# Trunk block with RWKV, mLSTM and retention mixing plus gated feed-forward

A Trainium2 kernel in Tile, and a series of changes to it. Each change is traced through the code, then its result is given.

The kernel runs one trunk block over 1024 tokens in two halves of 512. Its first phase projects the inputs and computes RWKV, mLSTM and retention heads; its second phase does the gated feed-forward, with a Winograd-style product scheme. Generators such as `rwkv_prep`, `rwkv_inverse` and `attention` emit instructions, and `weave` interleaves them by a modelled clock and named signals. The operands of the large weight matmuls are split into a high and a low float32r part by ScalarE and VectorE, and `three` accumulates three products in PSUM. Tracked dependencies on tiles order the engines, and tags with a fixed number of slots, such as `t` with nine and `misc` with three, bound what is live.

## The inputs

The reference program's inputs, by name, type and shape:

~~~text
x: float32 [1, 1024, 1024]
w_in: float32 [1, 1024, 3976]
ln1_g: float32 [1, 1024]
ln2_g: float32 [1, 1024]
lnf_g: float32 [1024]
m_conv: float32 [1, 4, 512]
m_b_i: float32 [1, 4]
m_b_f: float32 [1, 4]
m_ln_g: float32 [1, 256]
rw_mu: float32 [1, 1408]
rw_w0: float32 [1, 384]
rw_w_up: float32 [1, 64, 384]
rw_a0: float32 [1, 384]
rw_a_up: float32 [1, 64, 384]
rw_g_up: float32 [1, 128, 384]
rw_k_k: float32 [1, 384]
rw_k_a: float32 [1, 384]
rw_r_k: float32 [1, 384]
rw_ln_g: float32 [1, 384]
rw_ln_b: float32 [1, 384]
w_out: float32 [1, 1024, 1024]
w_gate: float32 [1, 1024, 2816]
w_up: float32 [1, 1024, 2816]
w_down: float32 [1, 2816, 1024]
~~~

## The kernel

This version passes the check below. Parts that the changes do not touch are left out, as marked.

~~~python
import math
from contextlib import ExitStack, nullcontext
from itertools import chain
import numpy as np
import concourse.bass as bass
import concourse.tile as tile
from concourse import mybir
from concourse._compat import with_exitstack
F32 = mybir.dt.float32
F32R = mybir.dt.float32r
AF = mybir.ActivationFunctionType
ALU = mybir.AluOpType
AX = mybir.AxisListType
PSUM = bass.MemoryType.PSUM
DRAM = bass.MemoryType.DRAM
P = 128
T = 1024
D = 1024
HF = 512
KT = 8
DH = 64
NC64 = 16
D_FF = 2816
FT = D_FF // P
EDEC = math.exp(-0.5)
M_INIT = -1e30
RMS_EPS = 1e-6
VEC = {}
# ... lines 29 to 35 left out
NVEC = _n
CST = {}
# ... lines 38 to 44 left out
NCST = _n
@with_exitstack
def trunk_kernel(ctx: ExitStack, tc: tile.TileContext, a: dict, out: bass.AP):
    nc = tc.nc
    V, S, G, PE, SY = nc.vector, nc.scalar, nc.gpsimd, nc.tensor, nc.sync
    const = ctx.enter_context(tc.tile_pool(name="const", bufs=1))
    act = ctx.enter_context(tc.tile_pool(name="act", bufs=4))
    dram = ctx.enter_context(tc.tile_pool(name="dram", bufs=1, space=DRAM))
    WRAW, WHL = 3, 4
    wp = ctx.enter_context(tc.tile_pool(name="wp", bufs=1))
    ev = ctx.enter_context(tc.tile_pool(name="ev", bufs=4))
    ps_a = ctx.enter_context(tc.tile_pool(name="ps_a", bufs=3, space=PSUM))
    ps_m = ctx.enter_context(tc.tile_pool(name="ps_m", bufs=3, space=PSUM))
    ps_c = ctx.enter_context(tc.tile_pool(name="ps_c", bufs=2, space=PSUM))
    def acc_tile():
        return ps_a.tile([P, HF], F32, name="acc", tag="acc")
    def misc_tile():
        return ps_m.tile([P, HF], F32, name="misc", tag="misc")
    def chain_tile():
        return ps_c.tile([P, HF], F32, name="chain", tag="chain")
    vec = const.tile([P, NVEC], F32, name="vec")
    SY.dma_start(out=vec, in_=a["vec"])
    def vc(name, i=0):
        lo = VEC[name][0] + i
        return vec[:, lo:lo + 1]
    def cc(name):
        lo, hi = CST[name]
        return cst[:, lo:hi]
    def split_hi(hi, src, scale=1.0):
        S.activation(hi, src, AF.Copy, scale=scale)
    def split_lo(lo, src, hi, eng=None):
        (eng or V).tensor_tensor(lo, src, hi.bitcast(F32), ALU.subtract)
    queue = [SY]
    def w_tile(k, n, name, dtype, bufs):
        return wp.tile([P, 528], dtype, name=name, tag=name, bufs=bufs)[:, 0:k * n].rearrange("p (k c) -> p k c", k=k)
    def w_part(src):
        raw = w_tile(*src.shape[1:], "wraw", F32, WRAW)
        queue[0].dma_start(out=raw, in_=src)
        return raw
    def w_split(raw, eng=None):
        hi, lo = (w_tile(*raw.shape[1:], n, F32R, WHL) for n in ("whi", "wlo"))
        split_hi(hi, raw)
        split_lo(lo, raw, hi, eng)
        return [(hi[:, j, :], lo[:, j, :]) for j in range(hi.shape[1])]
    def split_parts(parts, eng=None):
        return [w for p in parts for w in w_split(p, eng)]
    def load_w(src, eng=None):
        return split_parts([w_part(src[:, k:k + 4]) for k in (0, 4)], eng)
    def three(ps, w, xh, xl, ks=range(KT)):
        for k in ks:
            hi, lo = w[k]
            PE.matmul(ps, lhsT=hi, rhs=xh[:, k, :], start=(k == 0), stop=False)
            PE.matmul(ps, lhsT=hi, rhs=xl[:, k, :], start=False, stop=False)
            dense[0] = PE.matmul(ps, lhsT=lo, rhs=xh[:, k, :], start=False, stop=(k == KT - 1)).ins
    clock, events = [10.0], {}
    def late(eng):
        return tc.issue_after(next(i for i in reversed(nc.cur_bb.bb.instructions) if i.engine == eng.engine))
    dense = [None]
    def alternate(*rows):
        prev = None
        for pair in zip(*rows):
            with nullcontext() if prev is None else tc.issue_after(prev):
                for mm in pair:
                    prev = mm().ins
    def signal(name, after=0.0):
        events[name] = clock[0] + after
    def weave(gens, sharing):
        live = [[0.0, None, g] for g in gens + sharing]
        holder = None
        while live:
            ready = [math.inf if (holder and s is not holder and s[2] in sharing) else
                     max(s[0], events.get(s[1], math.inf)) if s[1] else s[0] for s in live]
            clock[0] = max(clock[0], min(ready))
            s = next(s for s, r in zip(live, ready) if r <= clock[0])
            with nullcontext() if s[2] in sharing or dense[0] is None else tc.issue_after(dense[0]):
                got = next(s[2], None)
            if s is holder:
                holder = None
            if got is None:
                live.remove(s)
            elif isinstance(got, str):
                s[0], s[1] = clock[0], got
            else:
                clock[0] += got[0]
                s[0], s[1] = clock[0] + got[1], None
                if len(got) == 3:
                    holder = s
    QUARTERS = (range(0, 2), range(2, 4), range(4, 6), range(6, 8))
    PART, TOK = 6 * 0.23, 12 * 0.47e-3
    def rms_stats(pool, acc, ntt, tag, dst):
# ... lines 135 to 138 left out
        ms = pool.tile([P, KT], F32, name="ms", tag=f"ms{tag}")
# ... lines 140 to 146 left out
    ym_dram = [dram.tile([HF, 256], F32, name=f"ym_dram{h}", tag=f"ym_dram{h}") for h in two]
    yw_dram = [dram.tile([2, P, HF], F32, name=f"yw_dram{h}", tag=f"yw_dram{h}") for h in two]
    gate_dram = [dram.tile([6, P, HF], F32, name=f"gate_dram{h}", tag=f"gate_dram{h}") for h in two]
    add_dram = [dram.tile([3, P, HF], F32, name=f"add_dram{h}", tag=f"add_dram{h}") for h in two]
    mqk_dram = [dram.tile([4, P, HF], F32, name=f"mqk_dram{h}", tag=f"mqk_dram{h}") for h in two]
    v_dram = [dram.tile([HF, 2048], F32, name=f"v_dram{h}", tag=f"v_dram{h}") for h in two]
    GT = const.tile([P, 2, KT, 4], F32, name="GT")
    rstd = const.tile([P, KT], F32, name="rstd_x")
    rdec = const.tile([P, KT, 6], F32, name="rdec")
    rhalf = const.tile([P, KT], F32, name="rhalf")
    RS = const.tile([P, T], F32, name="RS")
    def rows_of(q):
        return slice(q * 64, (q + 1) * 64)
    big = ctx.enter_context(tc.tile_pool(name="big", bufs=2))
    ph1 = ctx.enter_context(ExitStack())
    sb = ph1.enter_context(tc.tile_pool(name="sb", bufs=1, reuse_waits="tile"))
    at = ph1.enter_context(tc.tile_pool(name="at", bufs=1, reuse_waits="tile"))
    NT = 9
    LAT, CHAIN, INV, ATT, NORM, MIX = (1.2, 1.6), 3.4, 28.0, 4.0, 4.0, 1.6
    def tmp(shape=None, name="t"):
        t = sb.tile([P, 520], F32, name=name, tag="t", bufs=NT)
        if shape is None:
            return t[:, 0:HF]
        n = int(np.prod(shape[1:]))
        v = t[:shape[0], 0:n]
        if len(shape) == 3:
            v = v.rearrange("p (a b) -> p a b", b=shape[2])
        return v
    def etmp(n=HF, name="e"):
        return ev.tile([P, 516], F32, name=name, tag="ev")[:, 0:n]
    xh, xl = zip(*([act.tile([P, KT, HF], F32R, name="act", tag="act") for _ in two] for _ in two))
    raw = [big.tile([P, KT, HF], F32, name="x_raw", tag="E") for _ in two]
    cst = const.tile([P, NCST], F32, name="cst")
# ... lines 180 to 191 left out
    first += [w_cm(2), [sb.tile([P, KT, P], F32, name="first_w", tag="kb")]]
# ... lines 193 to 196 left out
    neghalf = const.tile([P, 16], F32, name="neghalf")
    G.memset(neghalf, -0.5)
    ones1 = const.tile([P, 1], F32, name="ones1")
    S.activation(ones1, neghalf[:, 0:1], AF.Copy, scale=-2.0)
    omu = const.tile([P, 11], F32, name="omu")
    V.tensor_scalar(omu, vec[:, VEC["mu"][0]:VEC["mu"][1]], -1.0, 1.0, ALU.mult, ALU.add)
    hka = const.tile([P, 3], F32, name="hka")
    V.tensor_scalar(hka, vec[:, VEC["k_a"][0]:VEC["k_a"][1]], 0.5, None, ALU.mult)
    oka = const.tile([P, 3], F32, name="oka")
    V.tensor_scalar(oka, vec[:, VEC["k_a"][0]:VEC["k_a"][1]], -0.5, 1.0, ALU.mult, ALU.add)
    hw0 = const.tile([P, 3], F32, name="hw0")
    V.tensor_scalar(hw0, vec[:, VEC["w0"][0]:VEC["w0"][1]], 0.5, None, ALU.mult)
    ha0 = const.tile([P, 3], F32, name="ha0")
    V.tensor_scalar(ha0, vec[:, VEC["a0"][0]:VEC["a0"][1]], 0.5, None, ALU.mult)
    up = sb.tile([P, 384], F32, name="up", tag="up")
# ... lines 212 to 255 left out
    w_hi, w_lo = (sb.tile([P, KT, P], F32R, name="first_hl", tag="X", bufs=2) for _ in two)
# ... lines 257 to 275 left out
    carries = sb.tile([P, 11], F32, name="carry", tag="carry")
# ... lines 277 to 297 left out
    def rwkv_proj():
        rp = lambda: tmp((P, HF + 1), "rp")
        tiles = [shift_mix(0, rp, lambda: sb.tile([P, HF], F32, name="wa", tag="wa", bufs=2), take_wa)]
        for i in range(3):
            if i:
                yield f"taken{i - 1}"
            for n, j in (("r", 2), ("k", 5), ("v", 8)):
                def take(h, m, n=n, i=i):
                    rkv[n, i, h] = m
                    if n == "v":
                        signal(f"rkv{i}{h}", 1.5)
                tiles.append(shift_mix(j + i, rp, tmp, take))
            if i == 0:
                yield from proj(*tiles[:3], ws=first, between=x_steps())
                tiles = tiles[3:]
            for tile_ in tiles:
                yield from proj(tile_)
            tiles = []
    c3 = lambda z: z.rearrange("p (c t) -> p c t", t=64)
    hv, hv_E = {}, {}
    def rwkv_prep():
        for i in range(3):
            for h in range(2):
                yield f"rkv{i}{h}"
                if i:
                    yield f"chain{i - 1}{h}"
                yield from rwkv_half(i, h, *(rkv[n, i, h] for n in "rkv"))
    def rwkv_half(i, h, r, k, v):
        ch = slice(i * P, (i + 1) * P)
        pa = misc_tile()
        PE.matmul(pa, lhsT=up[64:128, ch], rhs=wa[h][64:128, :], start=True, stop=True)
        pw = misc_tile()
        PE.matmul(pw, lhsT=up[0:64, ch], rhs=wa[h][0:64, :], start=True, stop=True)
        th = tmp(name="th")
        S.activation(th, pa, AF.Tanh, scale=0.5, bias=ha0[:, i:i + 1])
        cs = sb.tile([P, HF], F32, name="cs", tag="cs")
        S.activation(cs, pw, AF.Tanh, scale=0.5, bias=hw0[:, i:i + 1])
        kk = tmp(name="kk")
        S.activation(kk, k, AF.Copy, scale=vc("k_k", i))
        t1 = tmp(name="t1")
        S.activation(t1, kk, AF.Square)
        pn = misc_tile()
        for t in range(4):
            PE.matmul(pn[:, 2 * t:2 * t + 2], lhsT=t1[:, t * P:(t + 1) * P], rhs=cc("ind"), start=True, stop=True)
        rn = sb.tile([P, 8], F32, name="rn", tag="rn")
        V.tensor_scalar(rn, pn[:, 0:8], 1e-24, None, ALU.max)
        G.tensor_tensor(rn, rn, neghalf[:, 0:8], ALU.pow)
        yield 2.6, 4.0
        S.activation(t1, th, AF.Identity, scale=hka[:, i:i + 1], bias=oka[:, i:i + 1])
        V.tensor_tensor(k, k, t1, ALU.mult)
        V.scalar_tensor_tensor(t1, in0=r, scalar=vc("r_k", i), in1=k, op0=ALU.mult, op1=ALU.mult)
        pb = misc_tile()
        PE.matmul(pb, lhsT=cc("bones"), rhs=t1, start=True, stop=True)
        V.tensor_tensor(t1, pb, v, ALU.mult)
        S.activation(t1, t1, AF.Identity, bias=vc("ln_b", i))
        SY.dma_start(out=add_dram[h][i], in_=t1)
        X = sb.tile([P, 8, 2, 64], F32, name="X", tag="X", bufs=2)
        pt = misc_tile()
        for t in range(4):
            PE.matmul(pt[:, t * P:(t + 1) * P], lhsT=v[:, t * P:(t + 1) * P], rhs=cc("center"), start=True, stop=True)
        p4 = pt.rearrange("p (t q d) -> p t q d", t=4, q=2)
        S.copy(out=X[64:128, 1::2, 0, :], in_=p4[64:128, :, 0, :])
        S.copy(out=X[0:64, 0::2, 1, :], in_=p4[0:64, :, 1, :])
        S.copy(out=X[64:128, 0::2, 0, :], in_=p4[0:64, :, 0, :])
        S.copy(out=X[0:64, 1::2, 1, :], in_=p4[64:128, :, 1, :])
        V.tensor_scalar(cs, cs, 0.5, 0.5, ALU.mult, ALU.add)
        for z in (slice(z, z + P) for z in range(0, HF, P)):
            V.tensor_tensor_scan(cs[:, z], data0=cc("reset"), data1=cs[:, z], initial=0.0, op0=ALU.mult, op1=ALU.add)
        er = tmp((P, 8, 65), "er")
        G.memset(er[:, :, 0:1], 1.0)
        S.activation(er[:, :, 1:65], c3(cs), AF.Exp, scale=-EDEC)
        ek = cs
        S.activation(ek, cs, AF.Exp, scale=EDEC)
        if h:
            signal(f"taken{i}", 3.0)
        yield 2.0, 6.0
        pe = misc_tile()
        for t in range(4):
            for q in range(2):
                PE.matmul(pe[rows_of(q), t * P:(t + 1) * P],
                          lhsT=rn[:, 2 * t + q:2 * t + q + 1].broadcast_to([P, 64]), rhs=ident,
                          start=True, stop=True)
# ... lines 380 to 382 left out
        E = big.tile([P, 8, 2, 256], F32, name="E", tag="E")
        kb = sb.tile([P, 8, 2, 64], F32, name="kb", tag="kb")
        for q in range(2):
            rows = rows_of(q)
            V.tensor_tensor(kb[rows, :, q, :], c3(th)[rows], c3(ek)[rows], ALU.mult)
            V.tensor_tensor(kb[rows, :, 1 - q, :], c3(k)[rows], c3(ek)[rows], ALU.mult)
            V.tensor_tensor(E[rows, :, q, 128:192], c3(kk)[rows], er[rows, :, 0:64], ALU.mult)
            G.tensor_tensor(E[rows, :, q, 192:256], c3(r)[rows], er[rows, :, 1:65], ALU.mult)
        yield 1.2, 7.0
        for c0 in range(0, 8, 4):
            grams = [misc_tile().rearrange("p (c x) -> p c x", c=4) for _ in two]
            gram = lambda q, c: PE.matmul(grams[q][:, c, :], lhsT=kb[rows_of(q), c0 + c, :, :].rearrange("p a t -> p (a t)"),
                                          rhs=E[rows_of(q), c0 + c, q, 128:256], start=True, stop=True)
            alternate(*([lambda q=q, c=c: gram(q, c) for c in range(4)] for q in two))
            for q, g4 in enumerate(grams):
                rows, orow = rows_of(q), rows_of(1 - q)
                cs4 = slice(c0, c0 + 4)
                msk = cc("mask_k").unsqueeze(1).broadcast_to([P, 4, 64])
                V.tensor_tensor(E[orow, cs4, q, 192:256], g4[rows, :, 0:64], msk[rows], ALU.mult)
                V.tensor_tensor(E[orow, cs4, q, 128:192], g4[orow, :, 0:64], msk[orow], ALU.mult)
                V.tensor_tensor(E[:, cs4, q, 64:128], g4[:, :, 64:128],
                                cc("mask_r").unsqueeze(1).broadcast_to([P, 4, 64]), ALU.mult)
        dl = sb.tile([P, 8], F32, name="dl", tag="dl", bufs=3)
        G.tensor_copy(dl, er[:, :, 64])
# ... lines 407 to 423 left out
    def rwkv_inverse_issue(i, h, E):
        ab_d = dram.tile([2, 2, 8, 32, 32], F32, name="ab_d", tag=f"ab_d{i}{h}")
# ... lines 426 to 429 left out
    def rwkv_inverse():
        for i in range(3):
            for h in range(2):
                yield f"ab{i}{h}"
                E, ab_d = hv_E[i, h]
                MN = sb.tile([P, 32, 32], F32, name="MN", tag="MN")
                R = sb.tile([P, 8, 32], F32, name="R", tag="R")
                SY.dma_start(out=MN, in_=ab_d.rearrange("b q c s t -> (b q c) (s t)").unsqueeze(0).broadcast_to([4, 32, 1024]))
                SY.dma_start(out=R, in_=ab_d.rearrange("b q c (j g) t -> g (b q c) j t", g=4))
                yield 0.0, 11.0
                mf = MN.rearrange("p s t -> p (s t)")
                tv = ev.tile([P, 516], F32, name="rt", tag="ev")[:, 0:480].rearrange("p (s t) -> p s t", t=32)
                with late(V):
                    V.tensor_tensor(tv, mf[:, 34:34 + 15 * 66:66].unsqueeze(2).broadcast_to([P, 15, 32]), MN[:, 2:31:2], ALU.mult)
                V.tensor_tensor(MN[:, 1:30:2], MN[:, 1:30:2], tv, ALU.add)
                for u in range(1, 31, 2):
                    n, w = (u + 4) // 4, 31 - u
                    tv = sb.tile([P, 256], F32, name="rt", tag="tq", bufs=2)[:, 0:2 * n * w].rearrange("p (s j t) -> p s j t", j=2, t=w)
                    V.tensor_tensor(tv, R[:, 0:n, u:u + 2].unsqueeze(3).broadcast_to([P, n, 2, w]),
                                    MN[:, u:u + 2, u + 1:32].unsqueeze(1).broadcast_to([P, n, 2, w]), ALU.mult)
                    for j in range(2):
                        V.tensor_tensor(R[:, 0:n, u + 1:32], R[:, 0:n, u + 1:32], tv[:, :, j], ALU.add)
                yield 0.0, INV
                r_d = dram.tile([2, 2, 8, 32, 32], F32, name="r_d", tag=f"r_d{i}{h}")
                rf = R.rearrange("p s t -> p (s t)")
                for g in range(4):
                    G.memset(rf[lane(g), g::36], 1.0)
                SY.dma_start(out=r_d.rearrange("b q c (j g) t -> g (b q c) j t", g=4), in_=R)
                T11, Q = (sb.tile([P, 8, 32], F32, name="tq", tag="tq", bufs=2) for _ in two)
                for q in range(2):
                    for b in range(2):
                        SY.dma_start(out=E[blk(q, b), :, q, col(b)], in_=r_d[b, q].rearrange("c s t -> s c t"))
                yield 0.0, 9.0
                for q in range(2):
                    with late(V):
                        V.transpose(out=T11[blk(q, 0)], in_=E[blk(q, 0), :, q, col(0)])
                yield 0.0, 1.5
                pqr = misc_tile()
                q3, r3 = (pqr[:, z:z + 256].rearrange("p (c t) -> p c t", c=8) for z in (0, 256))
                for c in range(8):
                    for q in range(2):
                        PE.matmul(q3[blk(q, 1), c, :], lhsT=E[blk(q, 0), c, q, col(1)], rhs=T11[blk(q, 0), c, :],
                                  start=True, stop=True)
                for q in range(2):
                    S.copy(out=Q[blk(q, 1)], in_=q3[blk(q, 1)])
                for c in range(8):
                    for q in range(2):
                        PE.matmul(r3[blk(q, 0), c, :], lhsT=Q[blk(q, 1), c, :], rhs=E[blk(q, 1), c, q, col(1)],
                                  start=True, stop=True)
                for q in range(2):
                    S.copy(out=E[blk(q, 0), :, q, col(1)], in_=r3[blk(q, 0)])
                signal(f"inv{i}{h}", 2.5)
                yield 1.7, 3.0
    def rwkv_chain():
        for i in range(3):
            yield from rwkv_chain_pair(i)
    def rwkv_chain_pair(i):
        st = None
        for h in range(2):
# ... lines 489 to 491 left out
            for c in range(8):
                if c == 7 and h == 0:
                    yield f"prep{i}1"
                if c % 4 == 0:
                    if len(yws) > 1:
                        yield f"out{len(yws) - 2}"
                    yw = sb.tile([P, 4, 64], F32, name="yw", tag="yw", bufs=2)
                    var = sb.tile([P, 4], F32, name="yvar", tag="yvar", bufs=2)
                first, last = h == 0 and c == 0, h == 1 and c == 7
                if first:
                    st = sb.tile([P, 64], F32, name="st", tag="st", bufs=2)
# ... lines 503 to 506 left out
                pm = sb.tile([P, 64], F32, name="pm", tag="pm", bufs=2)
# ... lines 508 to 529 left out
                if not last:
                    nX, n = (X, c + 1) if c < 7 else (hv[i, 1]["X"], 0)
                    nst = sb.tile([P, 64], F32, name="st", tag="st", bufs=2)
# ... lines 533 to 538 left out
                S.activation(sb.tile([P, 64], F32, name="ysq", tag="ysq"), chn[:, 192:256], AF.Square,
# ... lines 540 to 549 left out
    def rwkv_out():
        yield "gate"
        for i in range(3):
            for h in range(2):
                yield f"prep{i}{h}"
                for b in range(2):
                    n = 4 * i + 2 * h + b
                    sl = slice(b * 256, b * 256 + 256)
                    gate = lambda: sb.tile([P, 256], F32, name="gate", tag="gate", bufs=2)
                    add, ga = gate(), gate()
                    SY.dma_start(out=add, in_=add_dram[h][i][:, sl])
                    SY.dma_start(out=ga, in_=gate_dram[h][3 + i][:, sl])
                    gl = gate()
                    SY.dma_start(out=gl, in_=gate_dram[h][i][:, sl])
                    yield f"yw{n}"
                    if i == 2:
                        yield f"proj{h}"
                    yw = yws[n]
                    pt = misc_tile()[:, 0:256]
                    for c in range(4):
                        for q in range(2):
                            o = rows_of(1 - q)
                            PE.matmul(pt[rows_of(q), c * 64:(c + 1) * 64], lhsT=yw[o, c, :], rhs=ident[o, o], start=True, stop=True)
                    signal(f"out{n}", 0.5)
                    with late(G):
                        G.tensor_tensor(add, add, ga, ALU.mult)
                    V.tensor_tensor(gl, gl, pt, ALU.mult)
                    V.tensor_tensor(gl, gl, add, ALU.add)
                    if i < 2:
                        SY.dma_start(out=yw_dram[h][i][:, sl], in_=gl)
                    else:
                        yh, yl = yT[h]
                        split_hi(yh[:, 7, sl], gl)
                        split_lo(yl[:, 7, sl], gl, yh[:, 7, sl])
                    yield 0.7, 0.0
    def rwkv_gate():
        gup = a_tile("gup")
        SY.dma_start(out=gup, in_=a["g_up"])
        def take(h, s):
            S.activation(s, s, AF.Tanh, scale=0.5)
            V.tensor_scalar(s, s, 0.5, 0.5, ALU.mult, ALU.add)
            for i in range(3):
                pg = misc_tile()
                PE.matmul(pg, lhsT=gup[:, i * P:(i + 1) * P], rhs=s, start=True, stop=True)
                for w in range(2):
                    g = etmp(name="g")
                    S.activation(g, pg, AF.Copy, scale=1.0 if w else vc("ln_g", i))
                    SY.dma_start(out=gate_dram[h][3 * w + i], in_=g)
# ... lines 598 to 600 left out
    def mlstm_proj(j):
        carry = sb.tile([P, 3], F32, name="carry3", tag="carry3", bufs=2)
# ... lines 603 to 622 left out
    def tok_proj(g, ts=range(KT)):
# ... lines 624 to 628 left out
        for part in [w_part(a[f"w_tm{g}"][:, k:k + 2]) for k in range(0, KT, 2)]:
            if nv:
                heads = part[:, :, 0:64 * nv].rearrange("p k (h d) -> p k h d", d=64)
                mean = sb.tile([P, 2, nv], F32, name="wmean", tag="wmean", bufs=2)
# ... lines 633 to 636 left out
        for t in ts:
# ... lines 638 to 640 left out
            if g in (2, 3, 4):
                rot = at.tile([P, P], F32, name="rot", tag="rot", bufs=2)
# ... lines 643 to 679 left out
    def a_tile(name, n=384, parts=P):
        return at.tile([P, 384], F32, name=name, tag="a", bufs=11)[0:parts, 0:n]
    def mlstm_gates():
# ... lines 683 to 697 left out
        bl_d = dram.tile([2, 32], F32, name="bl_d", tag="bl_d")
        SY.dma_start(out=bl_d[0].unsqueeze(1), in_=t1[:, P - 1:P])
        SY.dma_start(out=bl_d[1].unsqueeze(1), in_=gf[:, P - 1:P])
        m2 = at.tile([4, 2, 8], F32, name="m2", tag="m2")
        for w in range(2):
            SY.dma_start(out=m2[:, w], in_=bl_d[w].rearrange("(c h) -> h c", h=4))
        mp = at.tile([4, 9], F32, name="mp4", tag="mp4")
# ... lines 705 to 707 left out
        mp_d = dram.tile([32], F32, name="mp_d", tag="mp_d")
        SY.dma_start(out=mp_d.rearrange("(c h) -> h c", h=4), in_=mp[:, 0:8])
        mpl = at.tile([32, 1], F32, name="mpl", tag="mpl")
# ... lines 711 to 713 left out
        ng = at.tile([32, 1], F32, name="ngl", tag="ngl")
        V.tensor_scalar(ng, t1[:, P - 1:P], -1.0, None, ALU.mult)
        g_d = dram.tile([32, P], F32, name="g_d", tag="g_d")
# ... lines 717 to 722 left out
        dec = at.tile([32, 1], F32, name="dec", tag="dec")
        S.activation(dec, mpl, AF.Exp, bias=ng)
        d_d = dram.tile([32], F32, name="d_d", tag="d_d")
        SY.dma_start(out=d_d.unsqueeze(1), in_=dec)
        decr = at.tile([P, 8, 2], F32, name="decr", tag="decr")
        dfull = at.tile([P, 32], F32, name="dfull", tag="dfull")
# ... lines 729 to 732 left out
        tok = at.tile([P, 4, 8, 4], F32, name="gtok", tag="gtok")
# ... lines 734 to 738 left out
    CS, RR = {}, {}
    def head_norm(y, n, eps, sq, gate):
        S.activation(sq, y, AF.Square)
        var = sb.tile([P, 8], F32, name="var", tag="var", bufs=2)[:, 0:n]
# ... lines 743 to 751 left out
    def mlstm_load(c):
# ... lines 753 to 756 left out
        MV = a_tile("MV", 260).rearrange("p (h d) -> p h d", h=4)
# ... lines 758 to 768 left out
    def mlstm_exps(c, ws):
        for q, w in enumerate(ws):
            for p in range(2):
                hd = 2 * p + q
                S.activation(w[:, p, :], w[:, p, :], AF.Exp, scale=-1.0, bias=mg["gs"][:, c, hd:hd + 1])
    def mlstm_chunk(c, qT, kT, MV, ws):
        h2, sl = chunk_of(c)
        og = a_tile("og", 256)
        SY.dma_start(out=og, in_=v_dram[h2][sl, 256:512])
        hh = a_tile("hh", 260).rearrange("p (h d) -> p h d", h=4)
        scores = [misc_tile() for _ in two]
        for p in range(2):
            for q, pss in enumerate(scores):
                rows = rows_of(q)
                PE.matmul(pss[:, p * P:(p + 1) * P], lhsT=kT[rows, p, :], rhs=qT[rows, p, :], start=True, stop=True)
        for q, pss in enumerate(scores):
            rows = rows_of(q)
            V.scalar_tensor_tensor(ws[q], in0=pss[:, 0:256].rearrange("p (a b) -> p a b", a=2), scalar=0.125, in1=ws[q],
                                   op0=ALU.mult, op1=ALU.mult)
            po = misc_tile()
            p4 = po[:, 0:260].rearrange("p (w a e) -> p w a e", w=2, a=2)
            if c:
                for p in range(2):
                    PE.matmul(p4[:, 1, p, :], lhsT=qT[rows, p, :], rhs=CS["t"][rows, p, :], start=True, stop=True)
            for p in range(2):
                PE.matmul(p4[:, 0, p, :], lhsT=ws[q][:, p, :], rhs=MV[:, 2 * p + q, :], start=True, stop=True)
            dst = hh[:, q::2, :]
            if c:
                V.tensor_tensor(dst, p4[:, 1], mg["iw"][:, c, q::2].unsqueeze(2).broadcast_to([P, 2, 65]), ALU.mult)
                V.tensor_tensor(dst, dst, p4[:, 0], ALU.add)
            else:
                V.tensor_copy(dst, p4[:, 0])
        if c < KT - 1:
            pk = misc_tile()
            for p in range(2):
                PE.transpose(out=pk[:, p * P:(p + 1) * P], in_=kT[:, p, :], identity=ident)
            ks = a_tile("mks", 256).rearrange("p (h d) -> p h d", d=64)
            V.tensor_tensor(ks, pk[:, 0:256].rearrange("p (h d) -> p h d", d=64),
                            mg["sw"][:, c, :].unsqueeze(2).broadcast_to([P, 4, 64]), ALU.mult)
# ... lines 808 to 812 left out
            nw = at.tile([P, 2, 65], F32, name="CS", tag="CS", bufs=2)
# ... lines 814 to 821 left out
    def mlstm_finish(c, hh, og):
        h2, sl = chunk_of(c)
        y = hh[:, :, 0:64]
        dn = at.tile([P, 4], F32, name="dn", tag="dn", bufs=2)
# ... lines 826 to 830 left out
        SY.dma_start(out=ym_dram[h2][sl].rearrange("p (h d) -> p h d", d=64), in_=y)
    def ret_load(c):
        h2, sl = chunk_of(c)
        tiles = []
# ... lines 835 to 839 left out
    def ret_chunk(c, qt, kt, RV):
        h2, sl = chunk_of(c)
        qkT = []
        for z in (qt, kt):
            pk = misc_tile()
            for p in range(3):
                PE.transpose(out=pk[:, p * P:(p + 1) * P], in_=z[:, p * P:(p + 1) * P], identity=ident)
            zT = a_tile("rT").rearrange("p (k t) -> p k t", k=3)
            S.copy(out=zT, in_=pk[:, 0:384].rearrange("p (k t) -> p k t", k=3))
            qkT.append(zT)
        qT, kT = qkT
        y = a_tile("ry").rearrange("p (h d) -> p h d", d=64)
        scores = [misc_tile() for _ in two]
        for p in range(3):
            for q, pss in enumerate(scores):
                rows = rows_of(q)
                PE.matmul(pss[:, p * P:(p + 1) * P], lhsT=kT[rows, p, :], rhs=qT[rows, p, :], start=True, stop=True)
        for q, pss in enumerate(scores):
            rows = rows_of(q)
            sw = a_tile("rsw").rearrange("p (a t) -> p a t", a=3)
            V.scalar_tensor_tensor(sw, in0=cc("causal").unsqueeze(1).broadcast_to([P, 3, P]), scalar=1.0,
                                   in1=pss[:, 0:384].rearrange("p (a j) -> p a j", a=3), op0=ALU.is_lt, op1=ALU.mult)
            po = misc_tile()
            p3 = po[:, 0:192].rearrange("p (a e) -> p a e", a=3)
            if c:
                for p in range(3):
                    PE.matmul(p3[:, p, :], lhsT=qT[rows, p, :], rhs=RR["t"][rows, p, :], start=(p == 0), stop=False,
                              skip_group_check=True)
            for p in range(3):
                hd = 2 * p + q
                PE.matmul(p3[:, p, :], lhsT=sw[:, p, :], rhs=RV[:, hd * 64:hd * 64 + 64], start=(c == 0), stop=True,
                          skip_group_check=True)
            V.tensor_tensor(y[:, q::2, :], p3, cc("qdec")[:, q::2].unsqueeze(2).broadcast_to([P, 3, 64]), ALU.mult)
        if c < KT - 1:
            pr = misc_tile()
            p3 = pr[:, 0:192].rearrange("p (a e) -> p a e", a=3)
            for p in range(3):
                for q in range(2):
                    hd = slice((2 * p + q) * 64, (2 * p + q) * 64 + 64)
                    PE.matmul(p3[rows_of(q), p, :], lhsT=kt[:, hd], rhs=RV[:, hd], start=True, stop=True)
            nw = at.tile([P, 3, 64], F32, name="RR", tag="RR", bufs=2)
            if c:
                V.tensor_tensor(nw, p3, RR["t"], ALU.add)
                V.tensor_tensor(nw, nw, cc("cdec").unsqueeze(2).broadcast_to([P, 3, 64]), ALU.mult)
            else:
                V.tensor_tensor(nw, p3, cc("cdec").unsqueeze(2).broadcast_to([P, 3, 64]), ALU.mult)
            RR["t"] = nw
        return (y,)
    def ret_finish(c, y):
        h2, sl = chunk_of(c)
        rg = a_tile("rg").rearrange("p (h d) -> p h d", d=64)
        SY.dma_start(out=rg, in_=v_dram[h2][sl, 1664:2048].rearrange("p (h d) -> p h d", d=64))
        head_norm(y, 6, 1e-5, a_tile("ysq").rearrange("p (h d) -> p h d", d=64), rg)
    def ret_store(c, y):
        h2, sl = chunk_of(c)
        yh, yl = yT[h2]
# ... lines 896 to 902 left out
    x2_dram = [dram.tile([KT, P, HF], F32, name=f"x2_dram{h}", tag=f"x2_dram{h}") for h in two]
    def norms():
        for h in range(2):
            yield f"mlstm{h}"
            yield f"proj{h}"
            yh, yl = yT[h]
            for t in range(0, 4, 2):
                ym = tmp((P, 2, 256), "ym")
                SY.dma_start(out=ym, in_=ym_dram[h][t * P:(t + 2) * P].rearrange("(t p) c -> p t c", p=P))
                yield 0.0, 4.0
                for k in range(2):
                    pt = misc_tile()[:, 0:256]
                    for j in range(2):
                        PE.transpose(out=pt[:, j * P:(j + 1) * P], in_=ym[:, j, k * P:(k + 1) * P], identity=ident)
                    sl = slice(t * P, (t + 2) * P)
                    S.activation(yh[:, k, sl], pt, AF.Copy, scale=vc("m_ln_g", k))
                    V.scalar_tensor_tensor(yl[:, k, sl], in0=pt, scalar=vc("m_ln_g", k), in1=yh[:, k, sl].bitcast(F32),
                                           op0=ALU.mult, op1=ALU.subtract)
                yield 0.4, MIX
            for i in range(2):
                yield f"out{4 * i + 2 * h + 1}"
                yw = tmp(name="ywt")
                SY.dma_start(out=yw, in_=yw_dram[h][i])
                yield 0.0, 3.0
                with late(S):
                    split_hi(yh[:, 5 + i], yw)
                split_lo(yl[:, 5 + i], yw, yh[:, 5 + i])
            yield f"out{9 + 2 * h}"
            yield f"ret{h}"
            signal(f"normed{h}", 2.0)
# ... lines 933 to 955 left out
    def load_residual(h):
        x2.append(big.tile([P, KT, HF], F32, name=f"x2_{h}", tag="E"))
        for d in range(KT):
            SY.dma_start(out=x2[h][:, d, :], in_=a["xT"][:, d, h * HF:(h + 1) * HF])
    def out_proj():
        yield "normed0"
        load_residual(0)
        for d in range(KT):
            w = load_w(a["w_out"][d])
            for n, _ in enumerate(out_tile(0, d, w)):
                if n < 3:
                    yield PART, 0.0, True
            yield PART, 0.0
        yield "normed1"
    def second_norm(h, after=1):
        for _ in range(after):
            yield
        rs = const.tile([P, 4], F32, name=f"rs{h}", tag=f"rs{h}")
# ... lines 974 to 979 left out
    def fillers():
        yield from rwkv_gate()
        yield from tok_proj(0)
        for j in range(4):
            yield from mlstm_proj(j)
        gates = mlstm_gates()
        next(gates)
        for n, got in enumerate(tok_proj(1)):
            yield got
            if n in (5, 11):
                next(gates, None)
        signal("qkv_m", 5.0)
        for g in range(2, 5):
            yield from tok_proj(g)
        for h in range(2):
            for g in range(5, 8):
                yield from tok_proj(g, range(4 * h, 4 * h + 4))
                if g == 6:
                    signal(f"qkv_r{h}", 5.0)
            yT.append([act.tile([P, KT, HF], F32R, name="act", tag="act") for _ in two])
            signal(f"proj{h}", 5.0)
    def attention():
        def weigh(t, args):
            if len(args) == 4:
                with late(G):
                    mlstm_weights(t, args[-1])
        def exps(t, args):
            if len(args) == 4:
                with late(S):
                    mlstm_exps(t, args[-1])
        mlstm = ("mlstm", 4.2, mlstm_load, mlstm_chunk, mlstm_finish, None)
        ret = ("ret", 5.0, ret_load, ret_chunk, ret_finish, ret_store)
        for (name, cost, load, chunk, finish, store), start, ts in (
            (mlstm, "qkv_m", range(KT)), (ret, "qkv_r0", range(4)), (ret, "qkv_r1", range(4, KT)),
        ):
            yield start
            args, before = load(ts.start), None
            yield 0.0, 6.0
            weigh(ts.start, args)
            yield 0.0, 2.0
            exps(ts.start, args)
            for t in ts:
                y = chunk(t, *args)
                if t < ts.stop - 1:
                    args = load(t + 1)
                yield cost, ATT
                if t < ts.stop - 1:
                    weigh(t + 1, args)
                if store and before:
                    yield f"proj{t // 4}"
                    store(t - 1, *before)
                    yield 0.4, 0.0
                finish(t, *y)
                yield 0.0, NORM
                if t < ts.stop - 1:
                    exps(t + 1, args)
                before = y
                if t % 4 == 3:
                    if store:
                        yield 0.0, ATT
                        store(t, *y)
                        yield 0.4, 0.0
                    before = None
                    signal(f"{name}{t // 4}", 3.0)
    queue[0] = S
    weave([rwkv_chain(), rwkv_inverse(), rwkv_prep(), rwkv_out(), norms(), attention()],
          [rwkv_proj(), fillers(), out_proj()])
    queue[0] = SY
    ph1.close()
    with ExitStack() as ph3:
        sb = ph3.enter_context(tc.tile_pool(name="sb3", bufs=1, reuse_waits="tile"))
        act2 = ph3.enter_context(tc.tile_pool(name="act2", bufs=3, reuse_waits="tile"))
        NPRE, AHEAD = 1, 3
        op = {}
        def act2_tile():
            return act2.tile([P, KT, HF], F32R, name="act2", tag="act2")
        def split(n, ks, src):
            hi, lo = op[n]
            split_hi(hi[:, ks, :], src)
            split_lo(lo[:, ks, :], src, hi[:, ks, :])
        def first_half():
            z0 = x2[0]
# ... lines 1062 to 1090 left out
        a_dram = [dram.tile([P, FT, HF], F32, name=f"a_dram{h}", tag=f"a_dram{h}") for h in two]
        pre, direct = {}, {}
        DIRECT = range(FT - 4, FT)
        raws = (a["w_gate"], a["w_up"])
        state, silus = {}, []
        def wino(j, m):
            raw = {}
            def load():
                r = sb.tile([P, 4, HF], F32, name="rg", tag="rg", bufs=2)
# ... lines 1100 to 1104 left out
            def sums():
                a11, a12, a21, a22 = (raw[z] for z in (11, 12, 21, 22))
                s1 = raw["s1"] = etmp(name="s1") if first == 1 else sb.tile([P, HF], F32, name="s1x", tag="s1x", bufs=2)
# ... lines 1108 to 1148 left out
            def mult(n, w):
                if n == order[0]:
                    if m == 0:
                        st["work"] = big.tile([P, KT, HF], F32, name="work", tag="E")
# ... lines 1153 to 1196 left out
        GROUPS = (slice(0, 8), slice(8, 16), slice(16, FT))
        ah, fetched = {}, {}
        def fetch(h, f, n=4):
            r = fetched[h, f] = sb.tile([P, 4, HF], F32, name="rg", tag="rg", bufs=2)
            SY.dma_start(out=r[:, 0:n, :], in_=a_dram[h][:, f:f + n, :])
        def take(h, g, parts=None):
            gs = GROUPS[g]
            act_tile = lambda: act.tile([P, KT, HF], F32R, name="act", tag="act")
            if parts is None or parts.start == 0:
                ah[h, "t", g] = [new() for new in ((act_tile, act_tile), (act2_tile, act2_tile), (act2_tile, act_tile))[g]]
            hi, lo = ah[h, "t", g]
            for f in range(gs.start, gs.stop, 4)[parts or slice(None)]:
                here = [y for y in range(f, min(f + 4, gs.stop)) if h == 0 and y in DIRECT]
                n = min(4, gs.stop - f) - len(here)
                if n:
                    if (h, f) not in fetched:
                        fetch(h, f, n)
                    r = fetched.pop((h, f))
                parts = [(f + z, 2, r[:, z:z + 2, :]) for z in range(0, n, 2)] + [(y, 1, direct[y].unsqueeze(1)) for y in here]
                for y, m, src in parts:
                    o = slice(y - gs.start, y - gs.start + m)
                    split_hi(hi[:, o, :], src)
                    split_lo(lo[:, o, :], src, hi[:, o, :])
                    for z in range(m):
                        ah[h, y + z] = hi[:, o.start + z, :], lo[:, o.start + z, :]
        x3 = {}
        def final(h, sl, sqa):
            n = sl.stop - sl.start
            yield
            rs = sb.tile([P, 4], F32, name="rsc", tag="rsc", bufs=2)
# ... lines 1227 to 1231 left out
            for d in range(KT):
                o = wp.tile([P, 528], F32, name="o", tag=("whi", "wlo")[d % 2], bufs=WHL)[:, 0:n]
# ... lines 1234 to 1238 left out
        def down(h, d, sl):
            box = {}
            def mult(f0, w):
# ... lines 1242 to 1261 left out
                if d == 0:
                    sqa3[h] = sb.tile([P, HF], F32, name="sqa3", tag="pre", bufs=2 * NPRE)
# ... lines 1264 to 1270 left out
                        pass
                    ends[0] = final(h, sl, [sqa, sq])
            return [(lambda f=f: w_split(w_part(a["w_down"][d][:, f:min(f + 4, FT)])), lambda w, f=f: mult(f, w))
                    for f in ((0, 4, 8, 16, 12, 20) if (h, d) == (0, 0) else range(0, FT, 4))]
        ends = [iter(())]
        pairs = [wino(j, m) for j in range(FT // 2) for m in two]
        load_residual(1)
        hi0, lo0 = (act.tile([P, KT, HF], F32R, name="act", tag="act") for _ in two)
# ... lines 1279 to 1296 left out
        t7, t4 = (act.tile([P, KT, HF], F32R, name="act", tag="act") for _ in two)
# ... lines 1298 to 1304 left out
        for j in range(NPRE):
            ws = [load_w(raw[2 * j]) for raw in raws]
            ps = []
            for m in two:
                ps.append(acc_tile())
                product(ps[m], 1, ws[m][0:4], True, True, steps)
                pre[j, m] = sb.tile([P, HF], F32, name="pre", tag="pre", bufs=2 * NPRE)
# ... lines 1312 to 1328 left out
        for h in two:
            for d in range(KT):
                parts = [every] if h == 0 or d < KT - 1 else [slice(0, 256), slice(256, HF)]
                for sl in parts:
                    items += down(h, d, sl)
        ready = []
        for i in range(len(items) + AHEAD):
            if i < len(items):
                ready.append(items[i][0]())
            i -= AHEAD
            if i < 0:
                continue
            items[i][1](ready[i])
            ready[i] = None
            if i == last - 9:
                fetch(0, 0)
            for n, (g, z) in {last - 5: (0, 0), last - 4: (1, 0), last - 1: (2, 0), last: (1, 1), last + 1: (2, 1)}.items():
                if i == n:
                    take(0, g, slice(z, z + 1) if g else None)
            if i == last - 1:
                for h in two:
                    x3[h] = big.tile([P, KT, HF], F32, name="x3", tag="E")
# ... lines 1351 to 1377 left out
def _layout(inp):
# ... lines 1379 to 1413 left out
    vec[0:32, VEC["b_i"][0]] = np.tile(g["m_b_i"][0], 8)
    vec[0:32, VEC["b_f"][0]] = np.tile(g["m_b_f"][0], 8)
# ... lines 1416 to 1418 left out
def kernel(**inputs):
# ... lines 1420 to 1424 left out
    for name, v in ar.items():
        arrays[f"in_{name}"] = v
        aps[name] = nc.dram_tensor(f"in_{name}", v.shape, mybir.dt.from_np(v.dtype), kind="ExternalInput").ap()
    o = nc.dram_tensor("out_T", (D, T), F32, kind="ExternalOutput").ap()
# ... lines 1429 to 1433 left out
~~~

## The check

Each version is built for the chip and then run in the instruction-level simulator with its race detector on. The run must end, and the outputs must be finite and agree with the reference within bounds. A version can fail by a data race (a PSUM bank conflict among them), a semaphore race, a deadlock, NaN or inf, wrong values, a read of memory that it has not written, or a refusal by the build. The simulator fills memory that was never written with NaN and refuses most reads of bytes that still belong to an earlier tile. Tile gives a tile its slot at its first write; tiles of one tag take their slots in the order in which the code first writes them, while other ready work may be reordered; a deadlock over slots is found when the kernel is built.

## Change 1, to the kernel above

This one passes the check and is taken as given; a later change starts from it.

~~~diff
--- before.py
+++ after.py
@@ -391,9 +391,11 @@
         yield 1.2, 7.0
         for c0 in range(0, 8, 4):
             grams = [misc_tile().rearrange("p (c x) -> p c x", c=4) for _ in two]
-            gram = lambda q, c: PE.matmul(grams[q][:, c, :], lhsT=kb[rows_of(q), c0 + c, :, :].rearrange("p a t -> p (a t)"),
-                                          rhs=E[rows_of(q), c0 + c, q, 128:256], start=True, stop=True)
-            alternate(*([lambda q=q, c=c: gram(q, c) for c in range(4)] for q in two))
+            for c in range(4):
+                for q, g4 in enumerate(grams):
+                    rows = rows_of(q)
+                    PE.matmul(g4[:, c, :], lhsT=kb[rows, c0 + c, :, :].rearrange("p a t -> p (a t)"),
+                              rhs=E[rows, c0 + c, q, 128:256], start=True, stop=True)
             for q, g4 in enumerate(grams):
                 rows, orow = rows_of(q), rows_of(1 - q)
                 cs4 = slice(c0, c0 + 4)
@@ -463,7 +465,6 @@
                 for q in range(2):
                     with late(V):
                         V.transpose(out=T11[blk(q, 0)], in_=E[blk(q, 0), :, q, col(0)])
-                yield 0.0, 1.5
                 pqr = misc_tile()
                 q3, r3 = (pqr[:, z:z + 256].rearrange("p (c t) -> p c t", c=8) for z in (0, 256))
                 for c in range(8):
@@ -1271,7 +1272,7 @@
                         pass
                     ends[0] = final(h, sl, [sqa, sq])
             return [(lambda f=f: w_split(w_part(a["w_down"][d][:, f:min(f + 4, FT)])), lambda w, f=f: mult(f, w))
-                    for f in ((0, 4, 8, 16, 12, 20) if (h, d) == (0, 0) else range(0, FT, 4))]
+                    for f in range(0, FT, 4)]
         ends = [iter(())]
         pairs = [wino(j, m) for j in range(FT // 2) for m in two]
         load_residual(1)
@@ -1342,9 +1343,10 @@
             ready[i] = None
             if i == last - 9:
                 fetch(0, 0)
-            for n, (g, z) in {last - 5: (0, 0), last - 4: (1, 0), last - 1: (2, 0), last: (1, 1), last + 1: (2, 1)}.items():
-                if i == n:
-                    take(0, g, slice(z, z + 1) if g else None)
+            if i in (last - 5, last - 4):
+                take(0, i - last + 5)
+            elif i in (last - 1, last + 1):
+                take(0, 2, slice((i - last + 1) // 2, (i - last + 1) // 2 + 1))
             if i == last - 1:
                 for h in two:
                     x3[h] = big.tile([P, KT, HF], F32, name="x3", tag="E")
~~~

## Change 2, to the kernel above

~~~diff
--- before.py
+++ after.py
@@ -330,7 +330,7 @@
         PE.matmul(pw, lhsT=up[0:64, ch], rhs=wa[h][0:64, :], start=True, stop=True)
         th = tmp(name="th")
         S.activation(th, pa, AF.Tanh, scale=0.5, bias=ha0[:, i:i + 1])
-        cs = sb.tile([P, HF], F32, name="cs", tag="cs")
+        cs = tmp(name="cs")
         S.activation(cs, pw, AF.Tanh, scale=0.5, bias=hw0[:, i:i + 1])
         kk = tmp(name="kk")
         S.activation(kk, k, AF.Copy, scale=vc("k_k", i))
~~~

The change allocates `cs` in `rwkv_half` from `tmp`, the shared tag `t` with `NT` slots, instead of from its own tag `cs`. Two things are to be checked: whether the nine `t` slots cover every tile live between the first writes of `cs` and `t1`, with `r`, `k`, `v` of both halves counted, and whether `cs`, aliased as `ek`, keeps its slot until the `kb` products have read it.

`rwkv_proj` takes `r`, `k` and `v` of both halves from `tmp`: six of `NT = 9` slots. It starts pair 1 at `taken0`, while `rwkv_prep` must also pass `yield f"chain{i - 1}{h}"`, so all six stand when half 0 begins. `th`, `cs` and `kk` then take slots seven to nine, and `S.activation(t1, kk, AF.Square)` writes a tenth tile.

Every holder waits for `t1`. This half's `k` is read by `V.tensor_tensor(k, k, t1, ALU.mult)`, its `r` and `v` by later operations that write `t1`, and `th` by the activation into `t1`. `kk` is read again by the `E` product with `er`, which stands behind `t1` in the tag. The other half's three tiles are read by the next `rwkv_half`, whose `th` also stands behind `t1`.

`ek = cs` keeps `cs` until the `kb` products, and one of them multiplies `c3(k)[rows], c3(ek)[rows]` with the `k` that `t1` has scaled. So `cs` stays intact and stays held. Nine slots wait for the tenth tile, which waits for one of them.

Verdict: it deadlocks.

Result: the version deadlocked.

~~~text
DeadlockException: Deadlock detected!
Tile t1_2396 (needed by I-2397, InstActivation from kernel.py::338) is waiting for a slot of tag 't' of pool 'sb' (bufs=9); all of that tag's slots are held by cs_2392, kk_2394, t_1296, t_1352, t_1396, t_1477, t_1543, t_1648, th_2390.
Tile gate_2431 (needed by I-2433, InstDMACopy from kernel.py::560) is waiting for a slot of tag 'gate' (without tag= or offset=, a tile's tag is its name) of pool 'sb' (bufs=2); all of that tag's slots are held by gate_1962, gate_1966.
Tile wraw_3361 (needed by I-3362, InstDMACopy from kernel.py::82) is waiting for a slot of tag 'wraw' (without tag= or offset=, a tile's tag is its name) of pool 'wp' (bufs=3); all of that tag's slots are held by wraw_3355, wraw_3357, wraw_3359.
[cut]
~~~

## Change 3, to the kernel above

~~~diff
--- before.py
+++ after.py
@@ -74,12 +74,11 @@
         S.activation(hi, src, AF.Copy, scale=scale)
     def split_lo(lo, src, hi, eng=None):
         (eng or V).tensor_tensor(lo, src, hi.bitcast(F32), ALU.subtract)
-    queue = [SY]
     def w_tile(k, n, name, dtype, bufs):
         return wp.tile([P, 528], dtype, name=name, tag=name, bufs=bufs)[:, 0:k * n].rearrange("p (k c) -> p k c", k=k)
     def w_part(src):
         raw = w_tile(*src.shape[1:], "wraw", F32, WRAW)
-        queue[0].dma_start(out=raw, in_=src)
+        SY.dma_start(out=raw, in_=src)
         return raw
     def w_split(raw, eng=None):
         hi, lo = (w_tile(*raw.shape[1:], n, F32R, WHL) for n in ("whi", "wlo"))
@@ -360,6 +359,8 @@
         S.copy(out=X[0:64, 0::2, 1, :], in_=p4[0:64, :, 1, :])
         S.copy(out=X[64:128, 0::2, 0, :], in_=p4[0:64, :, 0, :])
         S.copy(out=X[0:64, 1::2, 1, :], in_=p4[64:128, :, 1, :])
+        cs = tmp(name="cs")
+        S.activation(cs, pw, AF.Tanh, scale=0.5, bias=hw0[:, i:i + 1])
         V.tensor_scalar(cs, cs, 0.5, 0.5, ALU.mult, ALU.add)
         for z in (slice(z, z + P) for z in range(0, HF, P)):
             V.tensor_tensor_scan(cs[:, z], data0=cc("reset"), data1=cs[:, z], initial=0.0, op0=ALU.mult, op1=ALU.add)
@@ -782,14 +783,15 @@
                 rows = rows_of(q)
                 PE.matmul(pss[:, p * P:(p + 1) * P], lhsT=kT[rows, p, :], rhs=qT[rows, p, :], start=True, stop=True)
         for q, pss in enumerate(scores):
-            rows = rows_of(q)
             V.scalar_tensor_tensor(ws[q], in0=pss[:, 0:256].rearrange("p (a b) -> p a b", a=2), scalar=0.125, in1=ws[q],
                                    op0=ALU.mult, op1=ALU.mult)
-            po = misc_tile()
-            p4 = po[:, 0:260].rearrange("p (w a e) -> p w a e", w=2, a=2)
-            if c:
-                for p in range(2):
-                    PE.matmul(p4[:, 1, p, :], lhsT=qT[rows, p, :], rhs=CS["t"][rows, p, :], start=True, stop=True)
+        yield 0.6, 1.4
+        p4s = [misc_tile()[:, 0:260].rearrange("p (w a e) -> p w a e", w=2, a=2) for _ in two]
+        if c:
+            carried = lambda q, p: PE.matmul(p4s[q][:, 1, p, :], lhsT=qT[rows_of(q), p, :], rhs=CS["t"][rows_of(q), p, :],
+                                             start=True, stop=True)
+            alternate(*([lambda q=q, p=p: carried(q, p) for p in range(2)] for q in two))
+        for q, p4 in enumerate(p4s):
             for p in range(2):
                 PE.matmul(p4[:, 0, p, :], lhsT=ws[q][:, p, :], rhs=MV[:, 2 * p + q, :], start=True, stop=True)
             dst = hh[:, q::2, :]
@@ -854,20 +856,21 @@
             for q, pss in enumerate(scores):
                 rows = rows_of(q)
                 PE.matmul(pss[:, p * P:(p + 1) * P], lhsT=kT[rows, p, :], rhs=qT[rows, p, :], start=True, stop=True)
-        for q, pss in enumerate(scores):
-            rows = rows_of(q)
-            sw = a_tile("rsw").rearrange("p (a t) -> p a t", a=3)
-            V.scalar_tensor_tensor(sw, in0=cc("causal").unsqueeze(1).broadcast_to([P, 3, P]), scalar=1.0,
+        sws = []
+        for pss in scores:
+            sws.append(a_tile("rsw").rearrange("p (a t) -> p a t", a=3))
+            V.scalar_tensor_tensor(sws[-1], in0=cc("causal").unsqueeze(1).broadcast_to([P, 3, P]), scalar=1.0,
                                    in1=pss[:, 0:384].rearrange("p (a j) -> p a j", a=3), op0=ALU.is_lt, op1=ALU.mult)
-            po = misc_tile()
-            p3 = po[:, 0:192].rearrange("p (a e) -> p a e", a=3)
-            if c:
-                for p in range(3):
-                    PE.matmul(p3[:, p, :], lhsT=qT[rows, p, :], rhs=RR["t"][rows, p, :], start=(p == 0), stop=False,
-                              skip_group_check=True)
+        yield 1.4, 1.4
+        p3s = [misc_tile()[:, 0:192].rearrange("p (a e) -> p a e", a=3) for _ in two]
+        if c:
+            carried = lambda q, p: PE.matmul(p3s[q][:, p, :], lhsT=qT[rows_of(q), p, :], rhs=RR["t"][rows_of(q), p, :],
+                                             start=(p == 0), stop=False, skip_group_check=True)
+            alternate(*([lambda q=q, p=p: carried(q, p) for p in range(3)] for q in two))
+        for q, p3 in enumerate(p3s):
             for p in range(3):
                 hd = 2 * p + q
-                PE.matmul(p3[:, p, :], lhsT=sw[:, p, :], rhs=RV[:, hd * 64:hd * 64 + 64], start=(c == 0), stop=True,
+                PE.matmul(p3[:, p, :], lhsT=sws[q][:, p, :], rhs=RV[:, hd * 64:hd * 64 + 64], start=(c == 0), stop=True,
                           skip_group_check=True)
             V.tensor_tensor(y[:, q::2, :], p3, cc("qdec")[:, q::2].unsqueeze(2).broadcast_to([P, 3, 64]), ALU.mult)
         if c < KT - 1:
@@ -1007,8 +1010,8 @@
             if len(args) == 4:
                 with late(S):
                     mlstm_exps(t, args[-1])
-        mlstm = ("mlstm", 4.2, mlstm_load, mlstm_chunk, mlstm_finish, None)
-        ret = ("ret", 5.0, ret_load, ret_chunk, ret_finish, ret_store)
+        mlstm = ("mlstm", 3.0, mlstm_load, mlstm_chunk, mlstm_finish, None)
+        ret = ("ret", 3.6, ret_load, ret_chunk, ret_finish, ret_store)
         for (name, cost, load, chunk, finish, store), start, ts in (
             (mlstm, "qkv_m", range(KT)), (ret, "qkv_r0", range(4)), (ret, "qkv_r1", range(4, KT)),
         ):
@@ -1019,7 +1022,7 @@
             yield 0.0, 2.0
             exps(ts.start, args)
             for t in ts:
-                y = chunk(t, *args)
+                y = yield from chunk(t, *args)
                 if t < ts.stop - 1:
                     args = load(t + 1)
                 yield cost, ATT
@@ -1041,10 +1044,8 @@
                         yield 0.4, 0.0
                     before = None
                     signal(f"{name}{t // 4}", 3.0)
-    queue[0] = S
     weave([rwkv_chain(), rwkv_inverse(), rwkv_prep(), rwkv_out(), norms(), attention()],
           [rwkv_proj(), fillers(), out_proj()])
-    queue[0] = SY
     ph1.close()
     with ExitStack() as ph3:
         sb = ph3.enter_context(tc.tile_pool(name="sb3", bufs=1, reuse_waits="tile"))
~~~

The change returns weight loads to `SY`, adds a second `cs` from `tmp` computed from `pw` after the `X` copies, and makes both chunk functions generators with grouped, alternated carried matmuls. Two things are to be checked: whether the `t` and `misc` slots suffice with the later `cs` and longer-held `pw`, and whether each `p3s` bank gets its `start=(p == 0)` matmul before the others that accumulate there.

At the first write of `t1`, tag `t` holds `r`, `k`, `v` of two halves, `th` and `kk`; `t1` is the ninth of `NT = 9`. The early `cs` keeps its own tag and is never read. The store to `add_dram` ends the use of `t1`, and the `center` matmuls are the last printed use of this half's `v`, so two slots come free for the second `cs` and `er`. `pw` holds one of three `misc` slots meanwhile. `scores`, `p4s` and `p3s` need two at once, and their VectorE readers wait for no later `misc` tile, so `pb` and `pt` get their turn and `pw` is read.

`alternate` emits `p = 0` for both `q`, then 1, then 2, and accesses to one bank keep that order. The Trainium skill ("PSUM — Partial Sum Buffer") states that the first-matmul flag clears the bits of its whole bank on the 32-partition quadrants that the matmul writes, and that later matmuls without the flag overwrite where a bit is clear and add where it is set. So, where `c` is above 0, `p = 0` clears, 1 and 2 overwrite their own 64 columns, and the `sws` products, emitted afterwards, add.

Verdict: it passes the check.

Result: the version passed the check.

## Change 4, to the kernel above

~~~diff
--- before.py
+++ after.py
@@ -330,7 +330,7 @@
         PE.matmul(pw, lhsT=up[0:64, ch], rhs=wa[h][0:64, :], start=True, stop=True)
         th = tmp(name="th")
         S.activation(th, pa, AF.Tanh, scale=0.5, bias=ha0[:, i:i + 1])
-        cs = sb.tile([P, HF], F32, name="cs", tag="cs")
+        cs = tmp(name="cs")
         S.activation(cs, pw, AF.Tanh, scale=0.5, bias=hw0[:, i:i + 1])
         kk = tmp(name="kk")
         S.activation(kk, k, AF.Copy, scale=vc("k_k", i))
@@ -463,7 +463,6 @@
                 for q in range(2):
                     with late(V):
                         V.transpose(out=T11[blk(q, 0)], in_=E[blk(q, 0), :, q, col(0)])
-                yield 0.0, 1.5
                 pqr = misc_tile()
                 q3, r3 = (pqr[:, z:z + 256].rearrange("p (c t) -> p c t", c=8) for z in (0, 256))
                 for c in range(8):
~~~

The change takes `cs` in `rwkv_half` from `tmp` instead of its own tag and drops the yield between the `T11` transposes and `pqr`. Two things are to be checked: whether the `pqr` matmuls read `T11` only after the transposes without that yield, and whether the `NT` slots of tag `t` hold `r`, `k`, `v` of both halves together with `th`, `cs`, `kk` and `t1`.

The transposes write `T11[blk(q, 0)]` on VectorE, and the `q3` matmuls name `rhs=T11[blk(q, 0), c, :]`. This is a tracked read after write, so each matmul waits for its transpose whether or not `yield 0.0, 1.5` stands between them. The yield only let other generators emit code, so this place holds.

For tag `t`, `rwkv_proj` supplies `r`, `k`, `v` of both halves: six of `NT = 9`. Pair 1 starts at `taken0`, while `rwkv_prep` still has `yield f"chain{i - 1}{h}"` to pass. Half 0 then writes `th`, `cs` and `kk`, which fills nine, and `S.activation(t1, kk, AF.Square)` asks for a tenth.

No holder can leave. `th` is read by the activation into `t1`; `r`, `k` and `v` of this half are read by operations that read or rewrite `t1`. `cs`, as `ek`, is multiplied with the `k` scaled by `t1`. `kk` waits for the product with `er`, which is behind `t1` in the tag, and the other half's three wait for the next `rwkv_half`, also behind it. The circle is closed.

Verdict: it deadlocks.

Result: the version deadlocked.

~~~text
DeadlockException: Deadlock detected!
Tile t1_2367 (needed by I-2368, InstActivation from kernel.py::338) is waiting for a slot of tag 't' of pool 'sb' (bufs=9); all of that tag's slots are held by cs_2363, kk_2365, t_1296, t_1352, t_1396, t_1487, t_1548, t_1660, th_2361.
Tile gate_2402 (needed by I-2404, InstDMACopy from kernel.py::559) is waiting for a slot of tag 'gate' (without tag= or offset=, a tile's tag is its name) of pool 'sb' (bufs=2); all of that tag's slots are held by gate_1923, gate_1927.
Tile whi_3398 (needed by I-3400, InstActivation from kernel.py::74) is waiting for a slot of tag 'whi' (without tag= or offset=, a tile's tag is its name) of pool 'wp' (bufs=4); all of that tag's slots are held by whi_2770, whi_2774, whi_2778, whi_2782.
[cut]
~~~

## Change 5, on top of change 1

~~~diff
--- before.py
+++ after.py
@@ -391,11 +391,9 @@
         yield 1.2, 7.0
         for c0 in range(0, 8, 4):
             grams = [misc_tile().rearrange("p (c x) -> p c x", c=4) for _ in two]
-            for c in range(4):
-                for q, g4 in enumerate(grams):
-                    rows = rows_of(q)
-                    PE.matmul(g4[:, c, :], lhsT=kb[rows, c0 + c, :, :].rearrange("p a t -> p (a t)"),
-                              rhs=E[rows, c0 + c, q, 128:256], start=True, stop=True)
+            gram = lambda q, c: PE.matmul(grams[q][:, c, :], lhsT=kb[rows_of(q), c0 + c, :, :].rearrange("p a t -> p (a t)"),
+                                          rhs=E[rows_of(q), c0 + c, q, 128:256], start=True, stop=True)
+            alternate(*([lambda q=q, c=c: gram(q, c) for c in range(4)] for q in two))
             for q, g4 in enumerate(grams):
                 rows, orow = rows_of(q), rows_of(1 - q)
                 cs4 = slice(c0, c0 + 4)
@@ -465,6 +463,7 @@
                 for q in range(2):
                     with late(V):
                         V.transpose(out=T11[blk(q, 0)], in_=E[blk(q, 0), :, q, col(0)])
+                yield 0.0, 1.5
                 pqr = misc_tile()
                 q3, r3 = (pqr[:, z:z + 256].rearrange("p (c t) -> p c t", c=8) for z in (0, 256))
                 for c in range(8):
~~~

The change issues the gram matmuls through `alternate` again and restores the yield between the `T11` transposes and the `pqr` matmuls. Two things are to be checked: whether each `gram` call uses the `grams`, `c0`, `q` and `c` of its own pass and the edges of `alternate` agree with the data dependencies, and whether `T11`, `E` and the `tq` slots stay intact while other generators run at the yield.

`gram` looks up `grams`, `c0`, `kb` and `E` when it is called, and `alternate` calls all eight lambdas before it returns, inside the same pass over `c0`. `q=q, c=c` binds the other two at creation. In `alternate`, `prev` is the `q = 1` matmul of a pair, and the next pair is issued after it. Every edge thus points from later code to earlier code, as the tracked dependencies do. The two tiles of `grams` are separate banks. The mask products write columns 128 to 255 of `E` only on `orow`, while the matmul of that `q` reads them on `rows`, so no edge opposes a data order.

`T11` and `Q` come from tag `tq` with two slots. In the printed code only `rwkv_inverse` uses that tag, and it is suspended during `yield 0.0, 1.5`, so no new `tq` tile is emitted. `T11` stays live until its last `q3` matmul. `E` has those matmuls and the later `S.copy` into it as pending accesses, so its `big` slot is not released either. `inv{i}{h}` is signalled only after that copy. The matmuls read what the transposes wrote.

Verdict: it passes the check.

Result: the version passed the check.

## Change 6, on top of change 3

~~~diff
--- before.py
+++ after.py
@@ -329,7 +329,7 @@
         PE.matmul(pw, lhsT=up[0:64, ch], rhs=wa[h][0:64, :], start=True, stop=True)
         th = tmp(name="th")
         S.activation(th, pa, AF.Tanh, scale=0.5, bias=ha0[:, i:i + 1])
-        cs = sb.tile([P, HF], F32, name="cs", tag="cs")
+        cs = tmp(name="cs")
         S.activation(cs, pw, AF.Tanh, scale=0.5, bias=hw0[:, i:i + 1])
         kk = tmp(name="kk")
         S.activation(kk, k, AF.Copy, scale=vc("k_k", i))
@@ -359,8 +359,6 @@
         S.copy(out=X[0:64, 0::2, 1, :], in_=p4[0:64, :, 1, :])
         S.copy(out=X[64:128, 0::2, 0, :], in_=p4[0:64, :, 0, :])
         S.copy(out=X[0:64, 1::2, 1, :], in_=p4[64:128, :, 1, :])
-        cs = tmp(name="cs")
-        S.activation(cs, pw, AF.Tanh, scale=0.5, bias=hw0[:, i:i + 1])
         V.tensor_scalar(cs, cs, 0.5, 0.5, ALU.mult, ALU.add)
         for z in (slice(z, z + P) for z in range(0, HF, P)):
             V.tensor_tensor_scan(cs[:, z], data0=cc("reset"), data1=cs[:, z], initial=0.0, op0=ALU.mult, op1=ALU.add)
~~~

The change allocates `cs` from `tmp` at its early place in `rwkv_half` and deletes the second `cs` allocation and activation after the `X` copies. Two things are to be checked: whether the nine slots of tag `t` suffice when `cs` is first written before `kk` and `t1` while `r`, `k`, `v` of both halves are live, and whether the later `V.tensor_scalar` and scan read the early `cs` intact.

In the version it starts from, the early `cs` has a tag of its own. Now it is a `tmp` tile and is written between `th` and `kk`. `rwkv_proj` has by then placed `r`, `k`, `v` of both halves of pair 1: it begins them at `taken0`, and `rwkv_prep` must further pass `yield f"chain{i - 1}{h}"`. Six tiles, `th`, `cs` and `kk` make nine of `NT = 9`. `S.activation(t1, kk, AF.Square)` is the first write of a tenth.

Releases all lie behind it. `th` is read by the activation into `t1`, `k` by `V.tensor_tensor(k, k, t1, ALU.mult)`, `r` and `v` by operations into `t1`. `kk` is needed with `er`, a later tile of the tag. The other half's `r`, `k`, `v` need the next `rwkv_half`, whose `th` is later too.

The `V.tensor_scalar` and the scans would read the early `cs` intact, since nothing rewrites it between. But `ek = cs` is still read beside the `k` that `t1` scales, so `cs` is held as well. `t1` waits for a slot, and all nine holders wait for `t1`.

Verdict: it deadlocks.

Result: the version deadlocked.

~~~text
DeadlockException: Deadlock detected!
Tile t1_2396 (needed by I-2397, InstActivation from kernel.py::337) is waiting for a slot of tag 't' of pool 'sb' (bufs=9); all of that tag's slots are held by cs_2392, kk_2394, t_1296, t_1352, t_1396, t_1477, t_1543, t_1648, th_2390.
Tile gate_2431 (needed by I-2433, InstDMACopy from kernel.py::559) is waiting for a slot of tag 'gate' (without tag= or offset=, a tile's tag is its name) of pool 'sb' (bufs=2); all of that tag's slots are held by gate_1962, gate_1966.
Tile whi_3337 (needed by I-3339, InstActivation from kernel.py::74) is waiting for a slot of tag 'whi' (without tag= or offset=, a tile's tag is its name) of pool 'wp' (bufs=4); all of that tag's slots are held by whi_2760, whi_2764, whi_2768, whi_2772.
[cut]
~~~
